# A change to a kernel

A Trainium2 kernel in raw Bass. Each change is traced through the code before it is run; then its result is given, and at the end why.

## The inputs

From the reference program:

~~~python
D_MODEL = 1024
BATCH = 1
SEQ = 1024
DEPTH = 1
N_MIXERS = 3
RMS_EPS = 1e-6
BLOCK = 128
NEG = -1e30
SWA_HEAD_DIM = 64
SWA_HEADS = D_MODEL // SWA_HEAD_DIM
SWA_KV_HEADS = SWA_HEADS // 8
SWA_GROUP = SWA_HEADS // SWA_KV_HEADS
WINDOW = 128
SB_HEAD_DIM = 64
SB_HEADS = D_MODEL // SB_HEAD_DIM
RET_QK_DIM = 256
RET_HEADS = D_MODEL // RET_QK_DIM
RET_V_DIM = 2 * RET_QK_DIM
D_FF = 4 * D_MODEL
N_A = len(range(0, DEPTH, N_MIXERS))
N_B = len(range(1, DEPTH, N_MIXERS))
N_C = len(range(2, DEPTH, N_MIXERS))
GRID_W = 64
CTX_LEN = 256
MLA_HEADS = 8
QK_NOPE = 64
QK_ROPE = 32
QK_DIM = QK_NOPE + QK_ROPE
V_DIM = 64
Q_LORA = 384
KV_LORA = 256
ROPE_THETA = 10000.0
Q_BLOCK = 128
F_GROUPS = 4
F_GROUP_DIM = 128
D_F = F_GROUPS * F_GROUP_DIM
OFF_Q = 0
OFF_KV = OFF_Q + Q_LORA
OFF_KPE = OFF_KV + KV_LORA
OFF_F = OFF_KPE + QK_ROPE
OFF_GA = OFF_F + D_F
OFF_GB = OFF_GA + D_MODEL
N_IN = OFF_GB + D_MODEL
N_EXPERTS = 16
D_EXPERT = 512
CAPACITY_FACTOR = 2
EPS = 1e-6
def setup_inputs(seed=0):
    out = dict(first_inputs(seed))
    for name, value in second_inputs(seed + 1).items():
        if name != "x":
            out[name + "_2"] = value
    return out
def setup_inputs(seed=0):
    import zlib
    import numpy as np
    out = dict(_drawn_inputs(seed))
    spreads = {}
    factors = {'attn_norm': 5.4,
     'mlp_norm': 3.021,
     'final_norm': 2.885,
     'swa_sinks': 2.858,
     'ctx_2': 8.0,
     'c_ctx_2': 8.0,
     'b_mod_2': 4.457,
     'norm1_g_2': 8.0,
     'q_a_norm_g_2': 8.0,
     'kv_a_norm_g_2': 8.0,
     'w_q_up_2': 4.603,
     'q_norm_g_2': 8.0,
     'k_norm_g_2': 8.0,
     'norm2_g_2': 8.0}
    for name, (base, spread) in spreads.items():
        noise = np.random.default_rng([zlib.crc32(name.encode()), seed]).standard_normal(out[name].shape)
        drawn = base * np.exp(spread * noise) if base else spread * noise
        out[name] = __import__('jax').numpy.asarray(drawn.astype(out[name].dtype))
    for name, factor in factors.items():
        out[name] = (out[name] * factor).astype(out[name].dtype)
    return out
~~~

## The kernel

This version passes the check below. Parts that the changes do not touch are left out, as marked.

~~~python
import itertools
from contextlib import ExitStack
import numpy as np
import concourse.bass as bass
from concourse import mybir
F32 = mybir.dt.float32
F32R = mybir.dt.float32r
U32 = mybir.dt.uint32
ALU = mybir.AluOpType
ACT = mybir.ActivationFunctionType
AX = mybir.AxisListType
P = 128
# ... lines 13 to 23 left out
O_U = O_X + 32 * KB
O_V = O_U + 64 * KB
# ... lines 26 to 29 left out
    def wait_ge(self, sem, value):
        if self.met.get(id(sem), 0) < value:
            self.met[id(sem)] = value
            self.e.wait_ge(sem, value)
# ... lines 34 to 51 left out
    def at(self, n):
        return self.sem, 16 * n
class Stage:
    def __init__(self, sem, name, pool=True):
        self.pe, self.act, self.dve = (Steps(sem(f"{name}_{e}")) for e in ("products", "act", "dve"))
# ... lines 57 to 67 left out
def _program(nc, A, out, ctx):
# ... lines 69 to 73 left out
    def at(name, shape, off, dt=F32):
        return nc.alloc_sbuf_tensor_at(name, [P] + list(shape), dt, offset=base + off)
    def pair(name, shape, off_hi, off_lo):
        return at(name + "_hi", shape, off_hi, F32R), at(name + "_lo", shape, off_lo, F32R)
    def bank(b, lo=0, hi=512):
        return psum[:, b, lo:hi]
    def two(b, c0=0, c1=1024):
        return psum[:, b:b + 2, :].rearrange("p b n -> p (b n)")[:, c0:c1]
    def half(i):
        return slice(512 * i, 512 * i + 512)
# ... lines 84 to 115 left out
    def claim(pe, b, n=1):
        for i in range(b, b + n):
            for mark in emptied.pop(i, ()):
                pe.wait_ge(*mark)
# ... lines 120 to 185 left out
    def make_hi(act, upto):
        while made["hi"] <= min(upto, len(tiles) - 1):
# ... lines 188 to 194 left out
            src, hi, _ = parts_of(x)
# ... lines 196 to 204 left out
    def use(pe, t):
        pe.wait_ge(w_lo, t + 1)
        return w_hl[tiles[t].place]
# ... lines 208 to 219 left out
        def plan_banks(self, but=()):
# ... lines 221 to 370 left out
    kv_b = [next_banks(1, (0, 1, 2, 3)) for _ in range(4)]
# ... lines 372 to 439 left out
    def in_pe(pe):
        wk, wv = use(pe, T_K), use(pe, T_V)
# ... lines 442 to 611 left out
    def swa_act(act):
# ... lines 613 to 619 left out
        def split(j, i):
            raw, hi, _ = out_of(j, i)
# ... lines 622 to 810 left out
    def swa_pe(pe):
        def queries(j, i, ks):
            w = use(pe, T_Q[j])
# ... lines 814 to 1098 left out
        T_S.append(sum_tile(S_X[s].buf(), (S_X[s].landed() if y is None else ml.dve("S", s),), step_done(s),
                            S_PLACES[s % 4]))
# ... lines 1101 to 1117 left out
    def so_pe(pe):
        for n in range(8):
            w = use(pe, T_SO[n])
# ... lines 1121 to 1423 left out
    def up_pe(pe):
        for g in range(N_G):
            for i in THEN if g else FIRST:
                b, (ts, h) = up_bank(g, i), OPERAND[i]
                w = use(pe, ts[g])
# ... lines 1429 to 1506 left out
        dve.e.tensor_tensor(x.buf(), x.buf(), y.buf(), op).then_inc(*ml.dve.one("S", s))
# ... lines 1508 to 1525 left out
    def x2_mark(n, h):
        q = max(y for y in range(7) if any((i, l) == (n // 4, h) for i, l, _ in TO[PASSES[y]]))
        return x_step(q, n, h)
    def x_step(q, n, h):
        return ml.dve("x", q, n % 4, [(i, l) for i, l, _ in TO[PASSES[q]]].index((n // 4, h)))
# ... lines 1531 to 1619 left out
    def down_pe(pe):
        def step(s, d, c2):
            q = s // 8
            b, w, x = dn_bank(q, d), use(pe, T_S[s]), use(pe, T_T[s])
# ... lines 1624 to 1686 left out
    def project(pe, gs, i, after=None):
        ws = [use(pe, T_F[g]) for g in gs]
# ... lines 1689 to 1964 left out
    def four_pe(pe):
# ... lines 1966 to 1980 left out
        def over_positions(g):
            ws = [use(pe, t) for t in T_DFT]
# ... lines 1983 to 2132 left out
    def gates_b_pe(pe):
        for j in range(8):
# ... lines 2135 to 2139 left out
            w = use(pe, T_GB[j])
# ... lines 2141 to 2147 left out
            w = use(pe, T_FO[j])
# ... lines 2149 to 2216 left out
    def ga_pe(pe, j):
        w = use(pe, T_GA[j])
# ... lines 2219 to 2225 left out
    def latent_pe(pe):
        for k in range(3):
            w = use(pe, T_QA[k])
# ... lines 2229 to 2235 left out
        for k in range(2):
            w = use(pe, T_KVA[k])
# ... lines 2238 to 2248 left out
        w = use(pe, T_KPE)[0]
# ... lines 2250 to 2385 left out
    def heads_pe(pe):
        for i3 in range(3):
            w = use(pe, T_QUP[i3])
# ... lines 2389 to 2400 left out
        w = use(pe, T_KUP)
# ... lines 2402 to 2410 left out
    def v_pe(pe, n):
        w = use(pe, T_VUP)
# ... lines 2413 to 2468 left out
        act.e.activation(d, s, ACT.Copy, scale=rk[:, n:n + 1]).then_inc(*hd.act.one("v", n))
# ... lines 2470 to 2585 left out
    S = psum[:, 0:5, :].rearrange("p b n -> p (b n)")
# ... lines 2587 to 2697 left out
    def attn_pe(pe):
        def turn_heads(who, h, i):
            D, nb, _ = heads_of(who)
# ... lines 2701 to 2720 left out
        for n in STEPS:
# ... lines 2722 to 2764 left out
            if x and x[0] == "row":
                _, c, i = x
# ... lines 2767 to 2971 left out
    rt = Stage(sem, "router", pool=False)
# ... lines 2973 to 3011 left out
    BHL = at("BHL", [1024], O_V + 36 * KB, F32R)
    LM = at("LM", [8, P], O_U + 12 * KB, F32R)
# ... lines 3014 to 3189 left out
    def merge_pe(pe):
        def ao(j, i, cs):
            b = ao_b[j, i]
            w = use(pe, T_AO[j])
# ... lines 3194 to 3208 left out
        for n in range(8):
            w = use(pe, T_OUT[n])
# ... lines 3211 to 3237 left out
    tops = at("tops", [128], O_U + 58 * KB)
    va, ia, vb, ib = (tops[:, o:o + 16] for o in (0, 32, 80, 112))
# ... lines 3240 to 3244 left out
    row_out = [Loads(sem(f"row_out{i}")) for i in range(5)]
# ... lines 3246 to 3260 left out
    for r in range(16):
        rt.dve.plan(("max8", r), ("idx8", r))
        if r < 15:
            rt.dve.plan(("out8", r))
    top_b = next_banks()
    rt.pe.plan(("top",))
    rt.dve.plan(("vrev",), ("idxf",), ("irev",), ("tops",), ("gcol",), ("pick",), ("step",), ("picked",), ("icf",),
                ("icol",))
    sm8, su8 = small[:, 0:8], small[:, 8:16]
    def router_pool(pool):
        for i, r in enumerate(ROWS):
# ... lines 3272 to 3274 left out
            pool.e.dma_start(dst[n * P:n * P + P, :], row[i % 5][:]).then_inc(row_out[i % 5].sem, 16)
    def row_act(act, i):
        r = ROWS[i]
        act.wait_ge(*rt.pe("row", r))
        if i > 4:
            act.wait_ge(*row_out[i % 5].at(i // 5))
        scale = r4[:, r:r + 1] if r < 8 else 1.0
        act.e.activation(row[i % 5][:], two(row_b[r]), ACT.Copy, scale=scale).then_inc(*rt.act.one("row", r))
    def router_act(act):
# ... lines 3284 to 3291 left out
        act.e.activation(BHL[0:72, :], two(bB_b)[0:72, :], ACT.Copy).then_inc(*rt.act.one("bh"))
# ... lines 3293 to 3295 left out
        for n in range(8):
            m = act.e.activation(LM[0:72, n, :], psum[0:72, sd_b, 0:P], ACT.Copy, scale=mask[0:72, n:n + 1])
# ... lines 3298 to 3301 left out
        for i in range(3, 16):
            row_act(act, i)
        make_hi(act, T_E0 + 3)
    def router_dve(dve):
        e = dve.e
        dve.wait_ge(*rt.pe("logits", 1))
        e.tensor_copy(lgT[0:32, half(1)], bank(lg_b + 1)[0:32, :]).then_inc(*rt.dve.one("lgT"))
        dve.wait_ge(*mg.act("n4", "sd", 1))
        e.reciprocal(r4, sd4).then_inc(*rt.dve.one("r"))
        dve.wait_ge(*rt.pe("turn"))
        aff_v = aff[:].rearrange("p (a b) e -> p a b e", b=2)
        e.tensor_reduce(aff[:], psum[:, lt_b, 0:256].rearrange("p (c h e) -> p c e h", c=8, h=2), AX.X, ALU.add).then_inc(
            *rt.dve.one("both"))
        dve.wait_ge(*rt.dve("both"))
        dve.wait_ge(*rt.dve("r"))
        e.tensor_tensor(aff_v, aff_v,
                        r4.rearrange("p (b a) -> p a b", b=2).unsqueeze(3).to_broadcast([P, 4, 2, 16]),
                        ALU.mult).then_inc(*rt.dve.one("byr"))
        dve.wait_ge(*rt.dve("byr"))
        dve.wait_ge(*rt.dve("cb"))
        e.tensor_tensor(aff[:], aff[:], cb.unsqueeze(1).to_broadcast([P, 8, 16]), ALU.add).then_inc(
            *rt.dve.one("plus"))
        dve.wait_ge(*rt.dve("plus"))
        e.tensor_reduce(sm8, aff[:], AX.X, ALU.max).then_inc(*rt.dve.one("max"))
        dve.wait_ge(*rt.dve("max"))
        e.tensor_tensor(aff[:], aff[:], by_expert(sm8), ALU.subtract).then_inc(*rt.dve.one("sub"))
        dve.wait_ge(*rt.act("sdh"))
        e.tensor_tensor(SDC[:, 32:40], sd4, f(SDC[:, 0:8]), ALU.subtract).then_inc(*rt.dve.one("sdl"))
        dve.wait_ge(*rt.act("exp"))
        e.tensor_reduce(su8, aff[:], AX.X, ALU.add).then_inc(*rt.dve.one("sum"))
        dve.wait_ge(*rt.dve("sum"))
        e.reciprocal(su8, su8).then_inc(*rt.dve.one("inv"))
        dve.wait_ge(*rt.dve("inv"))
        e.tensor_tensor(aff[:], aff[:], by_expert(su8), ALU.mult).then_inc(*rt.dve.one("aff"))
        dve.wait_ge(*rt.pe("aff"))
        e.tensor_copy(cur[0][0:32, :], bank(af_b)[0:32, :]).then_inc(*rt.dve.one("cur"))
        dve.wait_ge(*rt.dve("cur"))
        for r in range(16):
            c0, c1 = cur[r % 2][0:32, :], cur[1 - r % 2][0:32, :]
            v8, i8 = vals[0:32, 8 * r:8 * r + 8], idx[0:32, 8 * r:8 * r + 8]
            if r:
                dve.wait_ge(*rt.dve("out8", r - 1))
            e.max(v8, c0).then_inc(*rt.dve.one("max8", r))
            dve.wait_ge(*rt.dve("max8", r))
            e.max_index(i8, v8, c0).then_inc(*rt.dve.one("idx8", r))
            if r < 15:
                dve.wait_ge(*rt.dve("idx8", r))
                e.match_replace(c1, v8, c0, -1.0).then_inc(*rt.dve.one("out8", r))
        dve.wait_ge(*rt.dve("idx8", 15))
        e.tensor_copy(vrev[0:32, :], vals[0:32, ::-1]).then_inc(*rt.dve.one("vrev"))
        e.tensor_copy(idxf[0:32, :], idx[0:32, :]).then_inc(*rt.dve.one("idxf"))
        e.tensor_copy(irev[0:32, :], idx[0:32, ::-1]).then_inc(*rt.dve.one("irev"))
        dve.wait_ge(*rt.pe("top"))
        e.tensor_copy(tops[:], psum[:, top_b, 0:128]).then_inc(*rt.dve.one("tops"))
        dve.wait_ge(*rt.dve("tops"))
        e.tensor_tensor(gcol[:], va, vb, ALU.max).then_inc(*rt.dve.one("gcol"))
        e.tensor_tensor(pick[:], va, vb, ALU.is_ge).then_inc(*rt.dve.one("pick"))
        e.scalar_tensor_tensor(step[:], ib, 512.0, ia, ALU.add, ALU.subtract).then_inc(*rt.dve.one("step"))
        dve.wait_ge(*rt.dve("step"))
        e.tensor_tensor(step[:], step[:], pick[:], ALU.mult).then_inc(*rt.dve.one("picked"))
        dve.wait_ge(*rt.dve("picked"))
        e.scalar_tensor_tensor(icf[:], ib, 512.0, step[:], ALU.add, ALU.subtract).then_inc(*rt.dve.one("icf"))
        dve.wait_ge(*rt.dve("icf"))
        e.tensor_copy(icol[:], icf[:]).then_inc(*rt.dve.one("icol"))
        make_lo(dve, T_E0 + 3)
    def row_pe(pe, r):
        n = r % 8
        claim(pe, row_b[r], 2)
        if r == 0:
            pe.wait_ge(*rt.act("lm"))
            pe.wait_ge(*rt.act("bh"))
            pe.wait_ge(*rt.dve("dgA"))
        for k in range(8):
            o, x = two(row_b[r])[:, k * P:k * P + P], X[:, k, n * P:n * P + P]
            if r < 8:
                if k % 4 == 0:
                    pe.e.matmul(bank(row_b[r] + k // 4), LM[0:72, n, :], BHL[0:72, half(k // 4)], start=True, stop=False,
                                skip_group_check=True)
                m = pe.e.matmul(o, x, dgA[:, k, :], start=False, stop=k % 4 == 3, skip_group_check=True)
            else:
# ... lines 3382 to 3387 stand in the diff
        hand_over(lg_b, 1, rt.act("lgT"))
        row_pe(pe, 8)
        logits(pe, 7, 1).then_inc(*rt.pe.one("logits", 1))
        hand_over(lg_b + 1, 1, rt.dve("lgT"))
        nm4.sums(pe, 1)
        claim(pe, lt_b)
        pe.wait_ge(*rt.act("lgT"))
        pe.wait_ge(*rt.dve("lgT"))
        for n in range(8):
            o = 64 * (n % 4) + 32 * (n // 4)
            m = pe.e.transpose(psum[:, lt_b, o:o + 32], lgT[0:32, n * P:n * P + P], ident[0:32, 0:32])
        m.then_inc(*rt.pe.one("turn"))
        hand_over(lt_b, 1, rt.dve("byr"))
        claim(pe, bB_b, 2)
        pe.wait_ge(*rt.dve("sel"))
        pe.wait_ge(*rt.dve("dgBl"))
        for i in range(2):
            for x in range(2):
                m = pe.e.matmul(bank(bB_b + i)[0:72, :], sel[:, x, :],
                                dgB[x][:, 4 * i:4 * i + 4, :].rearrange("p a b -> p (a b)"), start=x == 0, stop=x == 1)
        m.then_inc(*rt.pe.one("bB"))
        hand_over(bB_b, 2, rt.act("bh"))
        row_pe(pe, 9)
        claim(pe, af_b)
        pe.wait_ge(*rt.dve("aff"))
        for n in range(4):
            m = pe.e.transpose(bank(af_b)[0:32, n * P:n * P + P], aff[:, 2 * n:2 * n + 2, :].rearrange("p a b -> p (a b)"),
                               ident[:])
        m.then_inc(*rt.pe.one("aff"))
        hand_over(af_b, 1, rt.dve("cur"))
        row_pe(pe, 10)
        claim(pe, sd_b)
        pe.wait_ge(*rt.dve("sdl"))
        pe.e.transpose(psum[0:72, sd_b, 0:P], f(SDC[:]), ident[:]).then_inc(*rt.pe.one("sdT"))
        hand_over(sd_b, 1, rt.act("lm"))
        claim(pe, g2_b, 2)
        pe.wait_ge(*rt.dve("dg2"))
        for i in range(2):
            m = pe.e.matmul(bank(g2_b + i), ones[:], dg2[:, 4 * i:4 * i + 4, :].rearrange("p a b -> p (a b)"),
                            start=True, stop=True)
        m.then_inc(*rt.pe.one("g2"))
        hand_over(g2_b, 2, rt.act("g2"))
# ... lines 3430 to 3435 stand in the diff
        m.then_inc(*rt.pe.one("top"))
        hand_over(top_b, 1, rt.dve("tops"))
    xg = [at(f"xg{i}", [1024], O_U + 4 * i * KB) for i in range(2)]
    xe = [pair(f"xe{i}", [8, P], O_U + (8 + 8 * i) * KB, O_U + (12 + 8 * i) * KB) for i in range(2)]
    hs = at("hs", [512], O_U + 24 * KB)
    hv = at("hv", [512], O_U + 26 * KB)
    hT = [pair("hT", [4, P], O_U + 28 * KB, O_U + 30 * KB)] * 15 + [pair("hT_last", [4, P], O_U, O_U + 2 * KB)]
    ye = [at(f"ye{i}", [1024], O_U + (32 + 4 * i) * KB) for i in range(2)]
    xg_in = [Loads(sem(f"xg_in{i}")) for i in range(2)]
    ye_out = [Loads(sem(f"ye_out{i}")) for i in range(2)]
    left_out = Loads(sem("left_out"))
    moe = Stage(sem, "moe", pool=False)
    xe_b, gu_b, ht_b, ye_b = next_banks(2), [next_banks() for _ in range(3)], next_banks(), next_banks(2)
    down_b = [ye_b] * 15 + [xe_b]
    ihf, ihalf = small[:, 104:106], at("ihalf", [2], O_U + 57 * KB + 64, U32)
    moe.dve.plan(("ihf0",), ("ihf1",), ("ihalf",))
    T_G, T_D = {}, {}
    def gu_bank(e_, y):
        return gu_b[(2 * e_ + y) % 3]
    LAST = [(0, 0), (0, 1), (1, 0), (2, 0), (3, 0), (1, 1), (2, 1), (3, 1)]
    T_E0 = len(tiles)
    def plan_gu(e_, c):
        for y in range(2):
            moe.pe.plan(("gu", e_, c, y))
            T_G[e_, c, y] = tile("w_e", 12 * e_ + 2 * c + y, moe.pe("gu", e_, c, y))
    def plan_turn(e_):
        moe.pe.plan(("turn", e_))
        moe.act.plan(("xe", e_))
        moe.dve.plan(("xe", e_))
    for steps in (moe.pe.plan, moe.act.plan, moe.dve.plan):
        for h in range(2):
            steps(("turn" if steps == moe.pe.plan else "xe", 0, h))
    for c in range(4):
        if c == 3:
            plan_turn(1)
        plan_gu(0, c)
    moe.act.plan(("silu", 0))
    moe.dve.plan(("hv", 0))
    for e_ in range(16):
        for c in range(4):
            if e_ < 15:
                plan_gu(e_ + 1, c)
            if c == 0 and e_ < 15:
                moe.pe.plan(("ht", e_))
                moe.act.plan(("ht", e_))
                moe.dve.plan(("ht", e_))
            if c == 1 and e_:
                moe.dve.plan(("ye", e_ - 1))
            if c == 2 and e_ < 14:
                plan_turn(e_ + 2)
        if e_ < 15:
            moe.act.plan(("silu", e_ + 1))
            moe.dve.plan(("hv", e_ + 1))
        for c in range(4):
            if (e_, c) == (14, 2):
                moe.pe.plan(("ht", 15))
                moe.act.plan(("ht", 15))
                moe.dve.plan(("ht", 15))
            if (e_, c) == (15, 1):
                moe.pe.plan(("left", 15))
            moe.pe.plan(("down", e_, c))
            T_D[e_, c] = tile("w_e", 12 * e_ + 8 + c, moe.pe("down", e_, c))
    moe.dve.plan(("ye_half", 15), ("ye", 15))
    for i in range(15):
        free = [rt.pe("logits", 1), mg.pe("n4", "sum", 1), mg.dve("lo", 7, 1)]
        if i in (4, 5):
            free.append(rt.pe("bB"))
        if i == 7:
            free.append(rt.pe("g2"))
# ... lines 3505 to 3511 stand in the diff
    place_tiles(T_F[0], T_E0, [(T_F[0] + k) % N_RAW for k in range(N_RAW)])
    place_tiles(T_E0, len(tiles), [(T_E0 + k) % N_RAW for k in range(N_RAW)] + list(range(N_RAW, N_RAW + 23)))
    def weights_sp(sp):
        for t in range(2, T_SO[7] + 1):
            load_tile(sp, t)
        up_sp(sp)
        down_sp(sp)
        for t in range(T_F[0], len(tiles)):
            load_tile(sp, t)
    def gather(pool, e_):
        i = e_ % 2
        if e_ > 1:
            pool.wait_ge(*moe.pe("turn", *((0, 1) if e_ == 2 else (e_ - 2,))))
        else:
            pool.wait_ge(*rt.pe("row", 7))
# ... lines 3527 to 3532 stand in the diff
    def moe_pool(pool):
        for e_ in range(3):
            gather(pool, e_)
        for e_ in range(16):
            i = e_ % 2
            if e_ < 13:
                gather(pool, e_ + 3)
            if e_ == 15:
                pool.wait_ge(*ye_out[0].at(8))
                pool.wait_ge(*moe.dve("ihalf"))
                for j, mark in enumerate((moe.dve("ye_half", 15), moe.dve("ye", 15))):
                    pool.wait_ge(*mark)
                    pool.e.indirect_dma_start(
                        out=out.rearrange("a (h c) -> (a h) c", h=2),
                        out_offset=bass.IndirectOffsetOnAxis(ap=ihalf[:, j:j + 1], axis=0),
                        in_=ye[1][:, half(j)], in_offset=None, compute_op=ALU.add).then_inc(
                            ye_out[1].sem if j else left_out.sem, 16)
                continue
            pool.wait_ge(*moe.dve("ye", e_))
            if e_:
                pool.wait_ge(*ye_out[1 - i].at((e_ + 1) // 2))
            else:
                for k in range(5):
                    pool.wait_ge(*row_out[k].at(4 if k == 0 else 3))
            pool.e.indirect_dma_start(
                out=out, out_offset=bass.IndirectOffsetOnAxis(ap=icol[:, e_:e_ + 1], axis=0), in_=ye[i][:],
                in_offset=None, compute_op=ALU.add).then_inc(ye_out[i].sem, 16)
    def flat(y):
        return y[:].rearrange("p a b -> p (a b)")
    def moe_act(act):
        def turn_in(e_):
            act.wait_ge(*moe.pe("turn", e_))
            if e_ > 1:
                act.wait_ge(*moe.pe("gu", e_ - 2, 3, 1))
            act.e.activation(flat(xe[e_ % 2][0]), two(xe_b), ACT.Copy).then_inc(*moe.act.one("xe", e_))
        def silu(e_):
            act.wait_ge(*moe.pe("gu", e_, 3, 0))
            if e_:
                act.wait_ge(*moe.dve("hv", e_ - 1))
            act.e.activation(hs[:], bank(gu_bank(e_, 0)), ACT.Silu).then_inc(*moe.act.one("silu", e_))
        def turned(e_):
            act.wait_ge(*moe.pe("ht", e_))
            if 0 < e_ < 15:
                act.wait_ge(*moe.pe("down", e_ - 1, 3))
            act.e.activation(flat(hT[e_][0]), bank(ht_b), ACT.Copy).then_inc(*moe.act.one("ht", e_))
        act.wait_ge(*rt.pe("row", 7))
        for h in range(2):
            act.wait_ge(*moe.pe("turn", 0, h))
            act.e.activation(flat(xe[0][0])[:, half(h)], bank(xe_b + h), ACT.Copy).then_inc(*moe.act.one("xe", 0, h))
        for c in range(4):
            if c == 3:
                turn_in(1)
            make_hi(act, T_G[0, c, 1] + 3)
        silu(0)
        for e_ in range(16):
            for c in range(4):
                if e_ < 15:
                    make_hi(act, T_G[e_ + 1, c, 1] + 3)
                if c == 0 and e_ < 15:
                    turned(e_)
                if c == 2 and e_ < 14:
                    turn_in(e_ + 2)
            if e_ == 14:
                silu(15)
            elif e_ < 15:
                make_hi(act, T_D[e_, 0] + 3)
                silu(e_ + 1)
            for c in range(4):
                if (e_, c) == (14, 2):
                    turned(15)
                make_hi(act, T_D[e_, c] + 3)
    def moe_dve(dve):
        def turn_in(e_):
            hi, lo = xe[e_ % 2]
            dve.wait_ge(*moe.act("xe", e_))
            dve.e.tensor_tensor(flat(lo), two(xe_b), f(flat(hi)), ALU.subtract).then_inc(*moe.dve.one("xe", e_))
        def times(e_):
            dve.wait_ge(*moe.act("silu", e_))
            dve.wait_ge(*moe.pe("gu", e_, 3, 1))
            if e_:
                dve.wait_ge(*moe.pe("ht", e_ - 1))
            dve.e.tensor_tensor(hv[:], bank(gu_bank(e_, 1)), hs[:], ALU.mult).then_inc(*moe.dve.one("hv", e_))
        def scale(e_, c0=0, c1=1024):
            if c1 == 512:
                dve.wait_ge(*moe.pe("left", e_))
            else:
                dve.wait_ge(*moe.pe("down", e_, 3))
            dve.wait_ge(*rt.act("g2"))
            dve.wait_ge(*rt.dve("gcol"))
            if e_ > 1:
                dve.wait_ge(*ye_out[e_ % 2].at(e_ // 2))
            m = dve.e.scalar_tensor_tensor(ye[e_ % 2][:, c0:c1], two(down_b[e_])[:, c0:c1], gcol[:, e_:e_ + 1], g2b[:, c0:c1],
                                           ALU.mult, ALU.mult)
            m.then_inc(*moe.dve.one("ye_half" if c1 == 512 else "ye", e_))
        def turned(e_):
            dve.wait_ge(*moe.act("ht", e_))
            dve.e.tensor_tensor(flat(hT[e_][1]), bank(ht_b), f(flat(hT[e_][0])), ALU.subtract).then_inc(
                *moe.dve.one("ht", e_))
        for j in range(2):
            dve.e.tensor_scalar(ihf[:, j:j + 1], icf[:, 15:16], 2.0, float(j), ALU.mult, ALU.add).then_inc(
                *moe.dve.one(f"ihf{j}"))
        dve.wait_ge(*moe.dve("ihf1"))
        dve.e.tensor_copy(ihalf[:], ihf).then_inc(*moe.dve.one("ihalf"))
        for h in range(2):
            dve.wait_ge(*moe.act("xe", 0, h))
            dve.e.tensor_tensor(flat(xe[0][1])[:, half(h)], bank(xe_b + h), f(flat(xe[0][0]))[:, half(h)],
                                ALU.subtract).then_inc(*moe.dve.one("xe", 0, h))
        for c in range(4):
            if c == 3:
                turn_in(1)
            make_lo(dve, T_G[0, c, 1] + 3)
        times(0)
        for e_ in range(16):
            for c in range(4):
                if e_ < 15:
                    make_lo(dve, T_G[e_ + 1, c, 1] + 3)
                if c == 0 and e_ < 15:
                    turned(e_)
                if c == 1 and e_:
                    scale(e_ - 1)
                if c == 2 and e_ < 14:
                    turn_in(e_ + 2)
            if e_ == 14:
                times(15)
            elif e_ < 15:
                make_lo(dve, T_D[e_, 0] + 3)
                times(e_ + 1)
            for c in range(4):
                if (e_, c) == (14, 2):
                    turned(15)
                make_lo(dve, T_D[e_, c] + 3)
        scale(15, 0, 512)
        scale(15, 512, 1024)
    def moe_pe(pe):
        def turn_in(e_):
            if e_:
                pe.wait_ge(*moe.dve("xe", *((0, 1) if e_ == 1 else (e_ - 1,))))
            pe.wait_ge(*xg_in[e_ % 2].at(e_ // 2 + 1))
            for k in range(8):
                m = pe.e.transpose(two(xe_b)[:, k * P:k * P + P], xg[e_ % 2][:, k * P:k * P + P], ident[:])
                if e_ == 0 and k % 4 == 3:
                    m.then_inc(*moe.pe.one("turn", 0, k // 4))
            if e_:
                m.then_inc(*moe.pe.one("turn", e_))
        def gate_up(e_, c):
            if e_ == 0:
                pe.wait_ge(*moe.dve("xe", 0, c // 2))
            if c == 0 and e_:
                pe.wait_ge(*moe.dve("xe", e_))
            for y in range(2):
                if c == 0 and y and e_:
                    pe.wait_ge(*moe.act("silu", e_ - 1))
                elif c == 0 and e_ > 1:
                    pe.wait_ge(*moe.dve("hv", e_ - 2))
                w = use(pe, T_G[e_, c, y])
                for k2 in range(2):
                    k = 2 * c + k2
                    m = mm3(pe.e, bank(gu_bank(e_, y)), [x[:, k, :] for x in xe[e_ % 2]], cols(w, k2, 512), k == 0, k == 7)
                m.then_inc(*moe.pe.one("gu", e_, c, y))
        def turn_hidden(e_):
            pe.wait_ge(*moe.dve("hv", e_))
            if e_:
                pe.wait_ge(*moe.dve("ht", e_ - 1))
# ... lines 3696 to 3705 stand in the diff
            gate_up(0, c)
        claim(pe, ht_b)
        claim(pe, ye_b, 2)
        for e_ in range(16):
            for c in range(4):
                if e_ < 15:
                    gate_up(e_ + 1, c)
                if c == 0 and e_ < 15:
                    turn_hidden(e_)
                if c == 2 and e_ < 14:
                    turn_in(e_ + 2)
            pe.wait_ge(*moe.dve("ht", e_))
            if 0 < e_ < 15:
                pe.wait_ge(*moe.dve("ye", e_ - 1))
            for c, j in LAST if e_ == 15 else [(c, j) for c in range(4) for j in range(2)]:
                if (e_, c, j) == (14, 2, 0):
                    turn_hidden(15)
                w = use(pe, T_D[e_, c])
                m = mm3(pe.e, bank(down_b[e_] + j), [x[:, c, :] for x in hT[e_]], cols(w, j, 512), c == 0, c == 3)
                if j:
                    m.then_inc(*moe.pe.one("down", e_, c))
                elif (e_, c) == (15, 3):
                    m.then_inc(*moe.pe.one("left", 15))
    with nc.Block() as block:
        @block.sync
        def _(e):
            sp = Eng(e)
            in_sp(sp)
            weights_sp(sp)
            sp.wait_ge(*ye_out[0].at(8))
            sp.wait_ge(*ye_out[1].at(8))
            sp.wait_ge(*left_out.at(1))
            for k in range(5):
                sp.wait_ge(*row_out[k].at(4 if k == 0 else 3))
        @block.gpsimd
        def _(e):
            pool = Eng(e)
            for stage in (in_pool, swa_pool, so_pool, down_pool, four_pool, gates_b_pool, heads_pool,
                          merge_pool, router_pool, moe_pool):
                stage(pool)
        @block.scalar
        def _(e):
            act = Eng(e)
            for stage in (in_act, swa_act, so_act, up_act, down_act, final_act, four_act, gates_b_act, latent_act, heads_act,
                          attn_act, merge_act, router_act, moe_act):
                stage(act)
        @block.vector
        def _(e):
            dve = Eng(e)
            for stage in (in_dve, swa_dve, so_dve, up_dve, down_dve, final_dve, four_dve, gates_b_dve, latent_dve, heads_dve,
                          attn_dve, merge_dve, router_dve, moe_dve):
                stage(dve)
        @block.tensor
        def _(e):
            pe = Eng(e)
            for stage in (in_pe, swa_pe, so_pe, up_pe, down_pe, final_pe, four_pe, gates_b_pe, latent_pe, heads_pe, attn_pe,
                          merge_pe, router_pe, moe_pe):
                stage(pe)
def slopes():
    return np.exp2(-8.0 * np.arange(1, 17, dtype=np.float32) / 16).astype(np.float32)
def constants():
    c = {"ident": np.eye(128, dtype=np.float32), "ones": np.ones((128, 128), np.float32)}
    qi, kj = np.arange(128)[:, None], np.arange(256)[None, :]
    dist = (128 + qi - kj).astype(np.float32)
    ok = (dist >= 0) & (dist < 128)
    sl = slopes()
    b = np.stack([np.where(ok, -sl[h] * dist, np.float32(-1e30)) for h in range(16)]).astype(np.float32)
    c["bias"] = np.ascontiguousarray(np.stack([b[:8], b[8:]], 1).transpose(0, 2, 1, 3))
    inv = (1.0 / (np.float32(10000.0) ** (np.arange(8, dtype=np.float32) / np.float32(8)))).astype(np.float32)
    t = np.arange(1024)
    def tab(pos):
        a = pos.astype(np.float32)[:, None] * inv[None]
        return np.concatenate([a, a], -1)
    ang = np.concatenate([tab(t // 64), tab(t % 64)], -1)
    sgn = np.tile(np.concatenate([-np.ones(8), np.ones(8)]), 2).astype(np.float32)
    r = np.concatenate([np.cos(ang), np.sin(ang) * sgn], -1).astype(np.float32)
    c["rope"] = np.ascontiguousarray(r.reshape(8, 128, 64).transpose(1, 0, 2))
    n = np.arange(128)
    a = 2 * np.pi * (np.outer(n, n) % 128) / 128
    s = 1.0 / np.sqrt(1024.0 * 128.0)
# ... lines 3786 to 3865 left out
~~~

## The check

Each version is built for the chip and then run in the instruction-level simulator with its race detector on. The run must end, and the outputs must be finite and agree with the reference within bounds. A version can fail by a data race, a semaphore race, a deadlock, NaN or inf, wrong values, a read of memory that it has not written, or a refusal by the build. The simulator fills memory that was never written with NaN and refuses most reads of bytes that still belong to an earlier tile. The race detector takes semaphore waits and drains, with what follows from them, as order. Queue order serves between TensorE's matmuls and transposes, except in the row-tile case below; on another engine it does not order a compute instruction's write after an earlier compute instruction's read, whatever the distance. It also counts as data races, when nothing orders them, two engines on one PSUM bank and 32-partition quadrant, reads included; two matmuls from different row tiles of one tiling mode into one bank and quadrant; and two Pool instructions in which different Q7 cores both read or both write the same 16 partitions, the cores being counted from each operand's start partition. A wait on an engine's compute instruction covers its earlier compute instructions. Most reads of SBUF or PSUM bytes last written under another tensor's name are refused, padding included.

## Change 1, to the kernel above

~~~diff
--- before.py
+++ after.py
@@ -3382,6 +3382,10 @@
                 m = pe.e.transpose(o, x, ident[:])
         m.then_inc(*rt.pe.one("row", r))
         hand_over(row_b[r], 2, rt.act("row", r))
+    def keep_going(pe, b, n):
+        w = use(pe, T_E0)[0]
+        for _ in range(n):
+            pe.e.matmul(bank(b), w[:, 0:P], w[:, 0:512], start=True, stop=True)
     def router_pe(pe):
         nm4.sums(pe, 0)
         logits(pe, 7, 0).then_inc(*rt.pe.one("logits", 0))
@@ -3430,6 +3434,8 @@
         for r in ROWS[3:]:
             row_pe(pe, r)
         claim(pe, top_b)
+        pe.wait_ge(*rt.dve("idx8", 13))
+        keep_going(pe, top_b, 9)
         pe.wait_ge(*rt.dve("irev"))
         for i, x in enumerate((vals, idxf, vrev, irev)):
             m = pe.e.transpose(psum[:, top_b, 32 * i:32 * i + 32], x[0:32, :], ident[0:32, 0:32])
@@ -3505,7 +3511,7 @@
         if i in (8, 9):
             free.append(rt.pe("row", 7))
         if i >= 10:
-            free += [row_out[k].at(4 if k == 0 else 3) for k in range(5)]
+            free += [row_out[k].at(4 if k == 0 else 3) for k in range(5)] + [xg_in[0].at(1)]
         slot_freed[N_RAW + i] = slot_freed.get(N_RAW + i, []) + free
     for i in range(8):
         slot_freed[N_RAW + 15 + i] = [rt.pe("row", 7), xg_in[0].at(1)]
@@ -3527,6 +3533,8 @@
             for k in range(5):
                 pool.wait_ge(*row_out[k].at(4 if k == 0 else 3))
         pool.wait_ge(*rt.dve("icol"))
+        if e_ == 1:
+            pool.wait_ge(*xg_in[0].at(1))
         pool.e.indirect_dma_start(
             out=xg[i][:], out_offset=None, in_=A["h2s"],
             in_offset=bass.IndirectOffsetOnAxis(ap=icol[:, e_:e_ + 1], axis=0)).then_inc(xg_in[i].sem, 16)
@@ -3696,10 +3704,11 @@
             for i in range(4):
                 m = pe.e.transpose(bank(ht_b, i * P, i * P + P), hv[:, i * P:i * P + P], ident[:])
             m.then_inc(*moe.pe.one("ht", e_))
+        for b in gu_b:
+            claim(pe, b)
+        keep_going(pe, gu_b[2], 14)
         claim(pe, xe_b, 2)
         turn_in(0)
-        for b in gu_b:
-            claim(pe, b)
         for c in range(4):
             if c == 3:
                 turn_in(1)
~~~

### Trace

1. The diff, in order.
   - `keep_going(pe, b, n)` is new. It takes `use(pe, T_E0)[0]` and issues n matmuls of 512 columns into bank b.
   - `router_pe` gains a wait on `idx8` 13 and nine such matmuls into `top_b`, before the `irev` wait.
   - Extra raw slots 10 to 14 gain `xg_in[0].at(1)` as a condition for loading.
   - `gather` for `e_ == 1` gains a Pool wait on `xg_in[0].at(1)`.
   - `moe_pe` claims the three `gu_b` banks before `claim(pe, xe_b, 2)` and issues 14 matmuls into `gu_b[2]`.

2. Operands of `keep_going`. `w_hl[...]` holds hi/lo pairs and `[0]` is used the same way in `w = use(pe, T_KPE)[0]`. Pairs are F32R, so stationary `w[:, 0:P]` and moving `w[:, 0:512]` share a dtype and lie in SBUF. The output is 512 fp32, exactly one 2 KiB bank, which is the limit the Trainium skill's PSUM page gives. `cols(w, k2, 512)` with `k2` up to 1 shows at least 1024 columns. `T_E0` is bound by `T_E0 = len(tiles)` before the Block runs the closure. Legal, as far as printed.

3. Is the source written before it is read? `use` waits `w_lo >= T_E0 + 1`, and DVE's lo part is formed from ACT's hi part. The hi/lo place belongs to T_E0 until `moe.pe("gu", 0, 0, 0)`, the user named in `T_G[e_, c, y] = tile(...)`. Both calls precede that product on the PE queue, and that product's increment is later than their reads. No overwrite by the next tile can slip in.

4. Can that `w_lo` wait be met? In `router_dve` the only printed `make_lo(dve, T_E0 + 3)` stands last, after `dve.wait_ge(*rt.pe("top"))`. PE increments `top` only after `keep_going`. If T_E0's lo were first made there, PE would wait for DVE and DVE for PE: a deadlock. Everything turns on how far `merge_dve` got, and those lines are left out.

5. What the printed lines say about that. Every printed expert step makes tiles three past the one in use: `T_G[0, c, 1] + 3`, `T_D[e_, c] + 3`. The last merge weights are `T_OUT[n]`, n to 7. If T_OUT[7] is directly before T_E0, the same lookahead reaches T_E0 + 2 in the merge, and the router's call to `T_E0 + 3` adds just one tile. ACT's `make_hi(act, T_E0 + 3)` after its rows fits too. The pattern favours T_E0 being ready, without proving it. The raw load of T_E0 takes one of the first N_RAW slots, so the new slot condition does not touch it.

6. `idx8` 13. DVE reaches it after `pe("aff")` and `cur`, both earlier on PE, with no wait on `top` inside the loop of 16. For r = 13 it needs `out8` 12 and then `max8` 13, both DVE's own. Closed by `dve.wait_ge(*rt.dve("out8", r - 1))`.

7. Bank `top_b`. `claim(pe, top_b)` precedes the nine matmuls, so former readers have finished. The four transposes then overwrite columns 0 to 127; PSUM writes land in issue order, and a transpose with its start flag does not add. `tops` reads just `0:128` after `rt.pe("top")`, which covers all nine. No reader touches the bank meanwhile.

8. Raw slots 10 to 14. SP would hold tile T_E0 + N_RAW + 10 until gather 0 lands. Gather 0 needs row 7, `row_out` and `icol`. Those need router work, whose newest weight need is T_E0, loaded earlier in SP order. Slots 15 to 22 already carry this mark. No cycle. Could another increment meet the value 16? The next on `xg_in[0]` is gather 2, issued after `moe.pe("turn", 0, 1)`, which itself follows PE's wait for 16. The full 16 therefore comes from gather 0 alone.

9. Pool's new wait. Gather 0 is issued in the previous trip and its DMA needs nothing from gather 1. Gather 1 merely starts later, increments `xg_in[1]`, and PE's turn 1 waits for that. Closes.

10. Moved claims. Two xe, three gu, one ht and two ye banks make eight. Marks left on the gu banks come from router readers (`row`), none waiting on a moe product. Row copies wait on `row_out`, which Pool issues in `router_pool`. No cycle arises from claiming before `turn_in(0)`.

11. `gu_b[2]` after 14 matmuls. `gu_bank(1, 0)` is (2+0) % 3 = 2, so the first real user is expert 1's gate, with start at `k == 0`; gates 0 use banks 0 and 1. ACT reads bank 2 only after `gu 1, 3, 0`. The junk is overwritten, in PE order. Middle and last experts are untouched.

12. Weighing. Races, PSUM conflicts, semaphore reuse and values all close. The riskiest new access is the read of T_E0 in `router_pe`: `pe.wait_ge(w_lo, t + 1)` orders it, and that wait is met only if the merge had already made the tile. The three-tile lookahead makes this likely. Forecast: a pass, with a deadlock at that wait as the alternative.

Verdict before the run: it passes the check (chance of passing: 76 in 100).

### Result

The version passed the check. It also gave the right result on a Trainium2 chip.

## Why change 1 passed

A near version failed with a data race:

~~~text
RaceCondition: Single-core race (core 0)
READ(BHL_296) without proper synchronization with prior op WRITE(rawe9_71) that updates raw_in12 to 208, but this READ only waited on raw_in12 >= 192. The prior op is SDMA packets on HWDGE queue of SP (qSPDynamicHW) engines 0,1,2,3,4,5,6,7,8,9,10,11,12,13,14,15 (#421 on engine 0).
Prior Instruction I-1272 :  SP DMACopy out=[dt.float32@rawe9_71_set:[[1024, 128], [1, 1024]]] in=[dt.float32@in_w_e_set+2097152:[[1024, 128], [1, 1024]]] queue=qSPDynamicHW mode=Copy oob_is_err=True cce_op=AluOpType.bypass single_packet=False ant_dge_precooked=True  update:S[raw_in12]+=16
[cut]
~~~

From that version to this one:

~~~diff
--- before.py
+++ after.py
@@ -3383,4 +3383,8 @@
         m.then_inc(*rt.pe.one("row", r))
         hand_over(row_b[r], 2, rt.act("row", r))
+    def keep_going(pe, b, n):
+        w = use(pe, T_E0)[0]
+        for _ in range(n):
+            pe.e.matmul(bank(b), w[:, 0:P], w[:, 0:512], start=True, stop=True)
     def router_pe(pe):
         nm4.sums(pe, 0)
@@ -3431,4 +3435,6 @@
             row_pe(pe, r)
         claim(pe, top_b)
+        pe.wait_ge(*rt.dve("idx8", 13))
+        keep_going(pe, top_b, 9)
         pe.wait_ge(*rt.dve("irev"))
         for i, x in enumerate((vals, idxf, vrev, irev)):
@@ -3701,7 +3707,5 @@
         for b in gu_b:
             claim(pe, b)
-        pe.wait_ge(*rt.dve("tops"))
-        for _ in range(12):
-            pe.e.matmul(bank(gu_b[2]), LM[0:72, 0, :], BHL[0:72, half(0)], start=True, stop=True)
+        keep_going(pe, gu_b[2], 14)
         claim(pe, xe_b, 2)
         turn_in(0)
~~~

The easiest break is the source of the filler products in `moe_pe`: by then SP is refilling old buffers with expert weights. The near version's filler read `LM` and `BHL` there. The message pairs a read of `BHL` with the DMA that writes `rawe9_71`. That DMA takes `raw_in12` to 208, while the read is covered only to 192, one load short. The printed slot conditions, such as `rt.pe("row", 7)` and `xg_in[0].at(1)`, wait for router readers and the first gather. None names the filler, and its wait on `rt.dve("tops")` says nothing about a later DMA.

Here `keep_going` reads `use(pe, T_E0)[0]` instead. `use` waits `pe.wait_ge(w_lo, t + 1)`, and the tile's reader mark is `moe.pe("gu", e_, c, y)`, for T_E0 the product (0, 0, 0). That product is issued after both filler calls on the same queue, so its mark covers them. The deciding rule is the check's: a wait on an engine's compute instruction covers its earlier compute instructions, so a buffer's release mark must stand on its last reader or after it.

The filler outputs are harmless: nine go to `top_b` before the transposes that overwrite columns 0 to 127, and 14 go to `gu_b[2]`, first used by `gu_bank(1, 0)` with `k == 0` as start.

The trace in hindsight. The forecast was right. Step 3 decided it: the T_E0 place is held until `moe.pe("gu", 0, 0, 0)`, later on PE than both filler calls, which is exactly what the near version's `BHL` read lacked. One phrase is false: step 6 puts `cur` on PE, while the code makes it a DVE copy, `e.tensor_copy(cur[0][0:32, :], bank(af_b)[0:32, :])`; it follows `rt.pe("aff")`, so the conclusion of that step stands. Steps 4 and 5 rested on the left-out merge lines and a guess from the three-tile lookahead; the run ended, so the wait for T_E0's lo part can be met before `top` and that deadlock doubt is settled. Step 10's account of which marks remain on the gu banks also leaned on unseen bank assignments; the clean run settles it for the check.

To carry over. When filler matmuls are added late in a kernel, check that the buffer they read is released by a mark that covers the last of them, such as one on a later compute instruction of the same engine, and not only by one set for its earlier readers.
